# A change to a kernel

A Trainium2 kernel in raw Bass. Each change is traced through the code before it is run; then its result is given, and at the end why.

## The inputs

From the reference program:

~~~python
D_MODEL = 1024
BATCH = 1
SEQ = 512
DEPTH = 1
RMS_EPS = 1e-6
NEG_INF = -1e30
S5_WIDTH = D_MODEL // 2
S5_GROUP = 16
S5_GROUPS = S5_WIDTH // S5_GROUP
S5_STATE = 64
N_Q_HEADS = 16
N_KV_HEADS = 4
HEAD_DIM = 64
Q_PER_KV = N_Q_HEADS // N_KV_HEADS
WINDOW = 128
ATTN_BLOCK = 128
N_BUCKETS = 32
MAX_DISTANCE = 128
PEER_HEADS = 8
PEER_KEY_DIM = 128
N_SUB_KEYS = 128
N_EXPERTS = N_SUB_KEYS * N_SUB_KEYS
PEER_TOPK = 16
PEER_TOKEN_BLOCK = 128
Q_WIDTH = N_Q_HEADS * HEAD_DIM
KV_WIDTH = N_KV_HEADS * HEAD_DIM
GATE_WIDTH = 2 * D_MODEL
IN_WIDTH = S5_WIDTH + Q_WIDTH + 2 * KV_WIDTH + GATE_WIDTH
DEPTH_2 = 2
A_HEADS = 4
A_QK_DIM = 64
A_V_DIM = 2 * A_QK_DIM
B_Q_HEADS = 8
B_KV_HEADS = 2
B_HEAD_DIM = 64
BAND_BLOCK = 128
C_HEADS = 4
C_Q_RANK = 384
C_KV_RANK = 256
C_NOPE_DIM = 128
C_ROPE_DIM = 64
C_V_DIM = 128
ROPE_THETA = 10000.0
Q_BLOCK = 128
MIX_WIDTH = 512
N_BRANCH = 3
D_FF = 2816
EPS = 1e-6
NEG_INF_2 = -1e30
A_QK_COLS = A_HEADS * 2 * A_QK_DIM
def setup_inputs(seed=0):
    out = dict(first_inputs(seed))
    for name, value in second_inputs(seed + 1).items():
        if name != "x":
            out[name + "_2"] = value
    return out
def setup_inputs(seed=0):
    import zlib
    import numpy as np
    out = dict(_drawn_inputs(seed))
    spreads = {}
    factors = {'ln1_g': 7.16,
     'b_gate': 8.0,
     's5_lambda_re': 8.0,
     's5_log_step': 2.674,
     's5_b_re': 3.605,
     's5_b_im': 3.636,
     's5_c_re': 3.603,
     's5_c_im': 3.57,
     'q_norm_g': 8.0,
     'k_norm_g': 8.0,
     'rel_bias_table': 5.329,
     'attn_sinks': 8.0,
     'ln2_g': 8.0,
     'peer_w_query': 2.982,
     'peer_sub_keys': 2.987,
     'peer_u': 3.305,
     'peer_v': 2.954,
     'b_gate_2': 8.0,
     'b_sinks_2': 25.291,
     'c_q_norm_2': 8.0,
     'c_kv_norm_2': 8.0,
     'a_subln_2': 4.993,
     'ffn2_norm_2': 4.389}
    for name, (base, spread) in spreads.items():
        noise = np.random.default_rng([zlib.crc32(name.encode()), seed]).standard_normal(out[name].shape)
        drawn = base * np.exp(spread * noise) if base else spread * noise
        out[name] = __import__('jax').numpy.asarray(drawn.astype(out[name].dtype))
    for name, factor in factors.items():
        out[name] = (out[name] * factor).astype(out[name].dtype)
    return out
~~~

## The kernel

This version passes the check below. Parts that the changes do not touch are left out, as marked.

~~~python
from contextlib import ExitStack
import numpy as np
import concourse.bass as bass
from concourse import mybir
F32 = mybir.dt.float32
F32R = mybir.dt.float32r
U32 = mybir.dt.uint32
ALU = mybir.AluOpType
ACT = mybir.ActivationFunctionType
AX = mybir.AxisListType
P = 128
T = 512
# ... lines 13 to 24 left out
AH, BH = 4, 8
C_SCALE = 192.0 ** -0.5
# ... lines 27 to 33 left out
def whole(n, k):
    return [[(0, k)] for _ in range(n)]
STAGES_1 = {
    "u": whole(4, 8), "q": whole(8, 8), "k": whole(4, 8), "v": whole(2, 8), "gate_s": whole(8, 8), "glu": whole(8, 4),
    "br_s": whole(8, 4), "gate_a": whole(8, 8), "br_a": whole(8, 8), "out": whole(8, 8), "query": whole(8, 8),
}
FFN_UP, FFN_DOWN = whole(2 * FF, 8), [list(W2_PARTS) for _ in range(8)]
# ... lines 41 to 48 stand in the diff
HI_STAGES = ("in_b", "in_c", "ukv", "uv", "out")
BESIDE_S5 = [("q", j) for j in range(8)] + [("k", j) for j in range(4)] + [("v", j) for j in range(2)] + [("gate_s", j) for j in range(8)]
BEFORE_S5 = 5
def beside_s5(step):
    if step == 0:
        return BESIDE_S5[:BEFORE_S5]
# ... lines 55 to 68 left out
        self.tiles = len(self.loads)
# ... lines 70 to 82 left out
AT_L, TILES_L, CHUNKS_L = places(STAGES_L, 0)
# ... lines 84 to 89 left out
class Signal:
    def __init__(self, sem, before, per):
        self.sem, self.before, self.per = sem, before, per
    def at(self, n, l, extra=0):
        if l is None:
            return n + extra
        if l is END:
            return self.before + DEPTH * self.per + n + extra
        return l * self.per + (self.before + n) + extra
# ... lines 99 to 102 left out
def build(nc, d):
    ctx = ExitStack()
    with ctx:
        base = (nc.sbuf_base + 511) // 512 * 512
        top = [base]
        def at(name, shape, dt, offset):
            return nc.alloc_sbuf_tensor_at(name, shape, dt, offset=offset)
# ... lines 110 to 121 left out
        ones = sb("ones", [P, P])
        ident = sb("ident", [P, P])
# ... lines 124 to 132 left out
        rel_b = sb("rel_b", [P, 3 * P])
        rope_c = sb("rope_c", [P, T])
        rope_s = sb("rope_s", [P, T])
        stat = sb("stat", [P, 64])
        rstd = sb("rstd", [P, T])
        small = sb("small", [P, 8])
        tick, eps, warm = small[:, 0:4], small[:, 4:5], small[:, 5:6]
# ... lines 140 to 161 left out
        qk = a("qk", [P, 11, T])
        vt = a("vt", [P, NB, T])
# ... lines 164 to 173 left out
        vf = at("vf", [P, NB, T], F32, region + 4 * T * (11 + 4 + 12 + 16))
        craw = at("craw", [P, 5, T], F32, region + 4 * T * (11 + 4 + 12))
        chh = at("chh", [P, 5, T], F32R, region + 4 * T * 15)
# ... lines 177 to 221 left out
        xn = a("xn", [P, KD, T])
# ... lines 223 to 263 left out
        score, turn, total = bank[4:6], bank[6], bank[7]
        def sig(name, before, per):
            return Signal(ctx.enter_context(nc.semaphore(name)), before, per)
# ... lines 267 to 273 left out
        sq_ready = sig("sq_ready", 24, 33)
# ... lines 275 to 278 left out
        total_read = sig("total_read", 2 + 5 + 8, 3 + 4 + 4 + 4)
        full_ready = sig("full_ready", 8, 9)
        group_added = sig("group_added", 0, 2)
        group_sum = sig("group_sum", 0, AH + 2)
        group_root = sig("group_root", 0, AH + 2)
        hi_ready = sig("hi_ready", 24, 33)
# ... lines 285 to 288 left out
        xn_ready = sig("xn_ready", 24, 33)
        op_ready = sig("op_ready", 16, 22 * 2 + 8 + 3)
        scored = sig("scored", 32 + 32 + 20, 32 + 32 + 16)
# ... lines 292 to 319 left out
        s5_turn = sem("s5_turn")
        brow_ready = sem("brow_ready")
        p_pick = sem("p_pick")
        p_best = sem("p_best")
        p_exp = sem("p_exp")
        p_gate = sem("p_gate")
# ... lines 326 to 331 stand in the diff
        p_kept = sem("p_kept")
        p_mixed_half = sem("p_mixed_half")
        p_turn = sem("p_turn")
        p_added = sem("p_added")
        x_turned = sem("x_turned")
# ... lines 337 to 344 left out
        def read_at(at_, j, l, extra=0):
            b, k = chunk_bank(at_, j)
            return acc_read[b].sem, acc_read[b].at(k + 1, l, extra)
# ... lines 348 to 351 left out
        SUB_KEY_PARTS = [(0, 0, 1), (0, 1, 1), (0, 2, 2), (0, 4, 4)] + [(tc, h0, 4) for tc in range(1, NB) for h0 in (0, 4)]
        ONE_AHEAD = {"xn": -KD, "sq": -KD, "added": 1 - KD}
        batch_work = [work[:, n, :] for n in range(4)] + [pt[:, 0, :]]
# ... lines 355 to 357 left out
        BATCH_C, BANKS_C = [[0, 1, 2], [3, 4]], [total, turn]
# ... lines 359 to 362 left out
        def p_tile_b(i):
            return [work[:, 0, :], work[:, 1, :], work[:, 2, :], work[:, 3, :], qk[:, 6, :], qk[:, 7, :]][i % 6]
        def item_1(i):
            pair, rest = divmod(i, 4)
            g, m = divmod(rest, 2)
            return 2 * pair + m, g
        def item_b(i):
            pair, rest = divmod(i, 2 * NB)
# ... lines 371 to 376 stand in the diff
                self.n = start
            def __getitem__(self, key):
                return self.n.get(key, 0)
            def next(self, key, k=1):
                self.n[key] = self.n.get(key, 0) + k
                return self.n[key]
# ... lines 383 to 390 left out
        def _(sp):
            for n in range(2):
                half = slice(n * KD // 2, (n + 1) * KD // 2)
                sp.dma_start(x[:, half, :], d["xT"].rearrange("(k p) t -> p k t", p=P)[:, half, :]).then_inc(x_loaded[n], 16)
            sp.dma_start(c1[:], d["cols1"]).then_inc(c1_loaded, 16)
            def load(n, l, source, nblk, extra=0):
# ... lines 397 to 400 left out
                sp.dma_start(raw[:, slot, 0:nblk * P], source).then_inc(w_loaded[slot], 16)
# ... lines 402 to 418 left out
                stage1(s, src)
            stage1("gate_a", "w8_1")
            sp.wait_ge(*read_at(AT_1["br_s"], 7, None))
            sp.dma_start(x[:], d["xT"].rearrange("(k p) t -> p k t", p=P)).then_inc(x_back, 16)
            for s in ("br_a", "out", "query"):
# ... lines 424 to 438 stand in the diff
                    with sp.Fori(0, 11) as i:
                        for j in range(4):
                            if up == "up1" and j == 2:
                                sp.wait_ge(p_mixed, NB * PICKS - 2)
                            load(a_.tile0 + j, l, rows_of("w8_l", base_row("w8_l", r + j) + i * (4 * P)), 8, i * 4)
                    per["w8_l"] += 44
                    a_, r = AT_L[down], per["w2_l"]
                    with sp.Fori(0, 2) as i:
                        for j in range(4):
                            for n, (k0, k1) in enumerate(W2_PARTS):
# ... lines 449 to 470 left out
        def _(gp):
            gp.memset(ones[:], 1.0).then_inc(made, 1)
            gp.memset(tick[:], 0.0).then_inc(made, 1)
            gp.memset(eps[:], EPS).then_inc(made, 1)
# ... lines 475 to 482 left out
            def split(n, l, nblk, extra=0, turns=0, behind_fetch=0):
# ... lines 484 to 498 left out
                else:
                    gp.drain()
# ... lines 501 to 562 left out
        def _(pe):
            def linear(at_, j, l, operand, ready=None, extra=(0, 0), share=(0, 1)):
                b, k_use = chunk_bank(at_, j)
                if share[0] == 0 and (l is not None or k_use > 0):
                    pe.wait_ge(acc_read[b].sem, acc_read[b].at(k_use, l, extra[1]))
                last = at_.chunks[j][-1][1] - 1
                for n, (k0, k1) in enumerate(at_.chunks[j]):
                    tile = at_.tile0 + at_.first[j] + n
                    slot = (tile if l is None else TILES_1 + tile) % RING
                    if share[0] == 0:
                        pe.wait_ge(w_split.sem, w_split.at(tile + 1, l, extra[0]))
                    step = (k1 - k0) // share[1] if share[1] > 1 else k1 - k0
                    for k in range(k0 + share[0] * step, k0 + (share[0] + 1) * step):
                        if ready and j == 0:
                            signal, first = ready
                            pe.wait_ge(signal.sem, signal.at(first + k + 1, l))
                        c = slice((at_.block(j) + k - k0) * P, (at_.block(j) + k - k0 + 1) * P)
                        ah, al = operand(k)
                        pe.matmul(bank[b][:], wh[:, slot, c], ah, start=k == 0, stop=False)
                        pe.matmul(bank[b][:], wh[:, slot, c], al, start=False, stop=False)
                        mm = pe.matmul(bank[b][:], wl[:, slot, c], ah, start=False, stop=k == last)
                    if share[0] == share[1] - 1:
                        mm.then_inc(product.sem, 1)
# ... lines 586 to 602 left out
            def normed(k):
# ... lines 604 to 620 left out
                    pe.wait_ge(sq_ready.sem, sq_ready.at(use.next("sq"), l))
# ... lines 622 to 631 left out
            def batch(norms, banks, l):
                for g, tiles_ in enumerate(norms):
                    for k in tiles_:
                        pe.wait_ge(sq_ready.sem, sq_ready.at(use.next("sq"), l))
                        mm = pe.matmul(banks[g][:], ones[:], batch_work[k], start=k == tiles_[0], stop=k == tiles_[-1])
                    mm.then_inc(group_sum.sem, 1)
# ... lines 638 to 678 left out
            def values(n, l, src, at_, j0):
                for f in range(n):
                    pe.wait_ge(*read_at(at_, j0 + f, l))
                    turn_tile(src(f), l)
# ... lines 683 to 709 left out
            pe.wait_ge(total_read.sem, total_read.at(use["total"], None))
# ... lines 711 to 763 left out
            def values_1(i):
# ... lines 765 to 769 left out
                for n in range(2):
                    qb = 2 * g + n
# ... lines 772 to 778 left out
            for j in range(0, pairs + 6, 2):
                if j < pairs:
# ... lines 781 to 783 left out
                    for n in range(2):
                        qb = 2 * g + n
                        nk = min(qb + 1, 2)
                        k0 = (qb + 1 - nk) * P
# ... lines 788 to 815 left out
            def sub_key_scores(n):
                tc, h0, heads = SUB_KEY_PARTS[n]
# ... lines 818 to 857 left out
            for k in range(KD):
                if k == KD // 2:
                    pe.wait_ge(*read_at(query, 4, None))
                    pe.wait_ge(*read_at(query, 5, None))
# ... lines 862 to 875 left out
            pe.wait_ge(*read_at(query, 6, None))
            pe.wait_ge(*read_at(query, 7, None))
# ... lines 878 to 898 left out
            with pe.Fori(0, DEPTH) as l:
# ... lines 900 to 923 left out
                for s in range(18):
                    if s < 16:
                        h, qb = divmod(s, NB)
                        for m in range(2):
                            if s > 0:
                                pe.wait_ge(score_read.sem, score_read.at(2 * s + m - 1, l))
                            pe.matmul(score[m][:], qk[64 * m:64 * m + 64, h, qb * P:(qb + 1) * P],
                                                qk[64 * m:64 * m + 64, 4 + h, :], start=True, stop=True).then_inc(scored.sem, 1)
# ... lines 932 to 949 left out
                pe.wait_ge(total_read.sem, total_read.at(use["total"], l))
                linear(AT_L["in_b0"], 1, l, normed, share=(1, 2))
                batch(BATCH_A, BANKS_A, l)
                for j in range(2, 4):
                    linear(AT_L["in_b0"], j, l, normed)
                a0 = use["xn"]
# ... lines 956 to 964 stand in the diff
                    qb = item_b(i)[1]
                    pe.wait_ge(prob_ready.sem, prob_ready.at(16 + i + 1, l))
                    turn_tile(p_tile_b(i), l, min(qb + 2, NB) - max(qb - 1, 0))
                def values_b(i):
                    h, qb = item_b(i)
                    r = 64 * (h % 2)
                    lo_, hi_ = max(qb - 1, 0), min(qb + 2, NB)
                    if i % 8 == 0:
# ... lines 973 to 979 stand in the diff
                        mm.then_inc(summed.sem, 1)
                for s in range(0, items_b + 6, 2):
                    if s < items_b:
                        if s > 1:
                            pe.wait_ge(score_read.sem, score_read.at(32 + s, l))
                        h, qb = item_b(s)
                        lo_, hi_ = max(qb - 1, 0), min(qb + 2, NB)
# ... lines 987 to 993 stand in the diff
                        turn_b(s - 4)
                    if s < items_b:
                        linear(AT_L["gate_b"], s // 4, l, normed, share=(s // 2 % 2, 2))
                    if 4 <= s < items_b + 4:
                        turn_b(s - 3)
                        values_b(s - 4)
# ... lines 1000 to 1020 stand in the diff
                value_linear(AT_L["uv"], 0, l, lambda k: (chh[:, 3 + k, :], chl[:, 3 + k, :]))
                pe.wait_ge(op_ready.sem, op_ready.at(use.next("op", 3), l))
                t_base = use["turn"]
                for s in range(18):
                    if s < 16 and s % 2 == 0:
                        h, qb = item_c(s)
# ... lines 1027 to 1030 left out
                        for m in range(2):
                            r = 64 * m
                            pe.matmul(score[m][:], qk[r:r + 64, 4 + h // 2, qb * P:(qb + 1) * P], qk[r:r + 64, 10, :],
                                      start=False, stop=True).then_inc(scored.sem, 1)
# ... lines 1035 to 1056 left out
        def _(act):
            use = Counter()
            def inverse_root(dst, sums, width):
                act.activation(dst, sums, ACT.Ln, bias=eps[:], scale=1.0 / width)
                act.drain()
                return act.activation(dst, dst, ACT.Exp, scale=-0.5)
            def norm(n, l, source, ready, width, hi, beside):
                for k in range(n):
# ... lines 1065 to 1068 left out
                    act.activation(work[:, use["sqbuf"] % 2, :], source(k), ACT.Square).then_inc(sq_ready.sem, 1)
# ... lines 1070 to 1073 left out
                if use["xn"] > 0:
                    act.wait_ge(xn_ready.sem, xn_ready.at(use["xn"], l))
                act.wait_ge(summed.sem, summed.at(use.next("total"), l))
                act.activation(rstd[:], total[:], ACT.Sqrt, bias=eps[:], scale=1.0 / width).then_inc(total_read.sem, 1)
                beside[n]()
                for k in range(n):
                    full, dst = hi(k)
                    act.wait_ge(full_ready.sem, full_ready.at(use.next("xn"), l))
                    act.activation(dst, full, ACT.Copy).then_inc(hi_ready.sem, 1)
            def high_and_square(k, l, gain, ready, warmed=True):
                act.wait_ge(*ready)
                act.activation(xh[:, k, :], x[:, k, :], ACT.Copy, scale=gain).then_inc(hi_ready.sem, 1)
# ... lines 1086 to 1088 left out
                act.activation(work[:, k % 2, :], x[:, k, :], ACT.Square).then_inc(sq_ready.sem, 1)
# ... lines 1090 to 1094 left out
            def root(l):
                act.wait_ge(summed.sem, summed.at(use.next("total"), l))
                inverse_root(rstd[:], total[:], D).then_inc(total_read.sem, 1)
            def token_root(l):
                act.wait_ge(turned.sem, turned.at(use.next("turn"), l))
                inverse_root(v_scale, turn[:, 0:NB], D).then_inc(turn_read.sem, 1)
                act.drain()
            def read_values(at_, j0, l, scaled):
                act.wait_ge(*whole_at(at_, j0 + NB - 1, l))
                for tb in range(NB):
                    b, _k = chunk_bank(at_, j0 + tb)
                    act.activation(vt[:, tb, :], bank[b][:], ACT.Copy, scale=v_scale[:, tb:tb + 1] if scaled else 1.0).then_inc(acc_read[b].sem, 1)
            def batch(norms, banks, l, source, ready, width, hi):
                act.wait_ge(xn_ready.sem, xn_ready.at(use["xn"], l))
                for k in sum(norms, []):
                    signal, count = ready(k)
                    act.wait_ge(signal, count)
                    act.activation(batch_work[k], source(k), ACT.Square).then_inc(sq_ready.sem, 1)
                for g, tiles_ in enumerate(norms):
                    act.wait_ge(group_sum.sem, group_sum.at(use["group"] + g + 1, l))
                    act.activation(batch_work[tiles_[0]], banks[g][:], ACT.Ln, bias=eps[:], scale=1.0 / width[g])
                act.drain()
                for tiles_ in norms:
                    root = batch_work[tiles_[0]]
                    act.activation(root, root, ACT.Exp, scale=-0.5).then_inc(group_root.sem, 1)
                use.next("group", len(norms))
                for k in sum(norms, []):
                    use.next("xn")
                    act.wait_ge(full_ready.sem, full_ready.at(use.next("full"), l))
                    act.activation(hi(k), source(k), ACT.Copy).then_inc(hi_ready.sem, 1)
# ... lines 1125 to 1131 left out
            def gate(at_, j, l, dst, bias):
# ... lines 1133 to 1194 left out
                    act.wait_ge(total_read.sem, total_read.at(use.next("total"), None))
# ... lines 1196 to 1233 left out
            for j in range(pairs + 5):
# ... lines 1235 to 1238 left out
                if j < pairs and j % 2 == 0:
                    act.wait_ge(max_ready.sem, max_ready.at(j // 2 + 1, None))
                    for i in (j, j + 1):
# ... lines 1242 to 1246 left out
                        act.activation(stat[:, 16 + c:18 + c], stat[:, c:c + 2], ACT.Exp,
                                       bias=c1[:, 48 + h:49 + h]).then_inc(exp_ready.sem, 1)
# ... lines 1249 to 1258 left out
            act.wait_ge(summed.sem, summed.at(use.next("total"), None))
# ... lines 1260 to 1281 left out
            for q in range(WINDOWS):
# ... lines 1283 to 1288 left out
                for g, size in enumerate(sizes):
# ... lines 1290 to 1296 left out
                    for n in range(n0, n0 + size):
                        if n >= DIAGS:
                            act.wait_ge(p_mixed, n - DIAGS + 1)
                        act.activation(diag[:, n % DIAGS, :], ident[:], ACT.Copy, scale=weight[:, n:n + 1]).then_inc(p_diag, 1)
# ... lines 1301 to 1313 left out
            with act.Fori(0, DEPTH) as l:
# ... lines 1315 to 1317 left out
                def gate_l(br, j, bias):
                    act.wait_ge(*read_at(AT_L[f"gate_{br}"], j, l))
                    act.activation(gates[:, j, :], gates[:, j, :], ACT.Tanh, bias=bias, scale=0.5).then_inc(gate_ready.sem, 1)
                def rounded(tile, l, extra=0, landed=0):
# ... lines 1322 to 1325 left out
                    act.activation(wh[:, slot, :], raw[:, rslot, :], ACT.Copy).then_inc(w_hi.sem, 1)
# ... lines 1327 to 1353 left out
                act.activation(cs[:, 40:42], cs[:, 40:42], ACT.Exp).then_inc(lam_exp.sem, 1)
# ... lines 1355 to 1368 left out
                batch(BATCH_A, BANKS_A, l, lambda k: oraw[:, k, :], lambda k: (total_read.sem, total_read.at(use["total"] - 3 + k, l)),
# ... lines 1370 to 1373 left out
                for s in range(items_b + 5):
                    if 4 <= s < items_b + 4:
                        i = s - 4
                        qb = item_b(i)[1]
                        w = (min(qb + 2, NB) - max(qb - 1, 0)) * P
                        copy_turn(pt[:, i % 2, 0:w], l, turn[:, 0:w])
                    if s < items_b and s % 2 == 0:
                        act.wait_ge(max_ready.sem, max_ready.at(16 + s // 2 + 1, l))
                        for i in (s, s + 1):
                            h, qb = item_b(i)
                            w = (min(qb + 2, NB) - max(qb - 1, 0)) * P
                            act.activation(p_tile_b(i)[:, 0:w], p_tile_b(i)[:, 0:w], ACT.Exp, bias=stat[:, i % 4:i % 4 + 1],
                                           accum_out=stat[:, 8 + i % 4:9 + i % 4])
                            act.activation(stat[:, 16 + i % 4:17 + i % 4], stat[:, i % 4:i % 4 + 1], ACT.Exp,
                                           bias=lc[:, LC["sink"] + h:LC["sink"] + h + 1]).then_inc(exp_ready.sem, 1)
                    if s >= 5 and s % 4 == 1:
                        m = (s - 5) // 4
# ... lines 1391 to 1398 stand in the diff
                for s in range(18):
                    if s < 16:
                        act.wait_ge(max_ready.sem, max_ready.at(32 + s + 1, l))
                        act.activation(work[:, s % 4, :], score[s % 2][:], ACT.Exp, bias=stat[:, s % 4:s % 4 + 1],
                                                    scale=C_SCALE, accum_out=stat[:, 8 + s % 4:9 + s % 4]).then_inc(exp_ready.sem, 1)
                    if 1 <= s <= 16:
                        h, qb = item_c(s - 1)
                        copy_turn(pt_c[h % 2][:, :, qb * P:(qb + 1) * P], l, turn[:].rearrange("p (b q) -> p b q", b=NB))
# ... lines 1407 to 1410 left out
                for j in range(KD):
                    act.wait_ge(mix_summed.sem, mix_summed.at(j + 1, l))
                    b, _k = chunk_bank(AT_L["br_c"], j)
                    act.activation(mixh[:, j, :], bank[b][:], ACT.Copy, scale=0.5).then_inc(mix_high.sem, 1)
# ... lines 1415 to 1429 left out
        def _(dve):
            use = Counter()
            settle = dve.drain
# ... lines 1433 to 1440 left out
            def norm(n, l, src, gain, emit):
                first = use["xn"]
                use.next("xn", n)
                for k in range(n + 1):
                    if k < n:
                        if k == 0:
                            dve.wait_ge(total_read.sem, total_read.at(use.next("total"), l))
# ... lines 1448 to 1450 left out
                        if k >= 2:
                            dve.wait_ge(xn_ready.sem, xn_ready.at(first + k - 1, l))
                        dve.scalar_tensor_tensor(emit(k)[0], src(k), gain(k), rstd[:], ALU.mult, ALU.mult).then_inc(full_ready.sem, 1)
                    if k >= 1:
                        full, hi, lo = emit(k - 1)
                        dve.wait_ge(hi_ready.sem, hi_ready.at(first + k, l))
                        dve.tensor_tensor(lo, full, f32(hi), ALU.subtract).then_inc(xn_ready.sem, 1)
                settle()
            def batch(norms, l, full, gain, hi, lo):
                first = use["xn"]
                flat = sum(norms, [])
                use.next("xn", len(flat))
                for n in range(len(flat) + 1):
                    if n < len(flat):
                        k = flat[n]
                        g = [k in tiles_ for tiles_ in norms].index(True)
                        if k == norms[g][0]:
                            dve.wait_ge(group_root.sem, group_root.at(use.next("group"), l))
                        dve.scalar_tensor_tensor(full(k), full(k), gain(k), batch_work[norms[g][0]], ALU.mult, ALU.mult).then_inc(full_ready.sem, 1)
                    if n >= 1:
                        k = flat[n - 1]
                        dve.wait_ge(hi_ready.sem, hi_ready.at(first + n, l))
                        dve.tensor_tensor(lo(k), full(k), f32(hi(k)), ALU.subtract).then_inc(xn_ready.sem, 1)
                settle()
            def low_and_add(k, l, gain):
                dve.wait_ge(hi_ready.sem, hi_ready.at(use.next("xn"), l))
                dve.scalar_tensor_tensor(xl[:, k, :], x[:, k, :], gain, f32(xh[:, k, :]), ALU.mult, ALU.subtract).then_inc(xn_ready.sem, 1)
                n = use.next("sq")
                if k > 0:
                    dve.wait_ge(sq_ready.sem, sq_ready.at(n, l))
# ... lines 1481 to 1484 left out
            def readout(at_, j, l, op, extra=(0, 0), times=1):
                dve.wait_ge(*whole_at(at_, j, l, extra[0]))
                b, _k = chunk_bank(at_, j)
                op(bank[b][:]).then_inc(acc_read[b].sem, 1)
# ... lines 1489 to 1607 left out
            dve.wait_ge(summed.sem, summed.at(use.next("total"), None))
# ... lines 1609 to 1659 left out
                    dve.wait_ge(summed.sem, summed.at(use.next("total"), None))
# ... lines 1661 to 1663 left out
            def key_norm(j):
                root = qk_work[2 + j % 2]
# ... lines 1666 to 1669 left out
            for j in range(4):
# ... lines 1671 to 1674 left out
                readout(AT_1["glu"], 2 * j, None,
                        lambda ps, t_=t_, j=j: dve.scalar_tensor_tensor(t_, work[:, j % 2, :], 1.0, ps, ALU.add, ALU.mult))
# ... lines 1677 to 1683 left out
            for j in range(8):
                dve.wait_ge(*read_at(AT_1["gate_s"], j, None))
                readout(AT_1["br_s"], j, None,
                        lambda ps, j=j: dve.scalar_tensor_tensor(mix1[:, j, :], gate_s[:, j, :], 1.0, ps, ALU.add, ALU.mult))
# ... lines 1688 to 1694 left out
            for t in range(pairs // 2 + 3):
                if t < pairs // 2:
                    c = 4 * (t % 2)
                    for i in (2 * t, 2 * t + 1):
# ... lines 1699 to 1701 left out
                        for n in range(2):
                            k0 = P if g == 0 and n == 0 else 2 * n * P
# ... lines 1704 to 1721 left out
                    dve.wait_ge(summed.sem, summed.at(use.next("total"), None))
# ... lines 1723 to 1737 left out
            for j in range(8):
                dve.wait_ge(*read_at(AT_1["gate_a"], j, None))
                readout(AT_1["br_a"], j, None,
                        lambda ps, j=j: dve.scalar_tensor_tensor(work[:, 2 + j % 2, :], gate1[:, j, :], 1.0, ps, ALU.add, ALU.mult))
# ... lines 1742 to 1750 left out
            dve.wait_ge(total_read.sem, total_read.at(use.next("total"), None))
# ... lines 1752 to 1884 left out
            with dve.Fori(0, DEPTH) as l:
                use = Counter()
                def rstd_ready():
                    dve.wait_ge(total_read.sem, total_read.at(use.next("total"), l))
                def scaled(dst, scale=None):
                    if scale is None:
                        return lambda ps: dve.tensor_tensor(dst, ps, rstd[:], ALU.mult)
                    return lambda ps: dve.scalar_tensor_tensor(dst, ps, scale, rstd[:], ALU.mult, ALU.mult)
# ... lines 1893 to 1916 left out
                def branch(br, first):
                    for j in range(8):
                        dve.wait_ge(gate_ready.sem, gate_ready.at("abc".index(br) * KD + j + 1, l))
                        g_ = gates[:, j, :]
                        if first:
                            readout(AT_L[f"br_{br}"], j, l,
                                    lambda ps, j=j, g_=g_: dve.scalar_tensor_tensor(mix[:, j, :], g_, 1.0, ps, ALU.add, ALU.mult))
# ... lines 1924 to 1939 left out
                    if br == "c":
                        mix_rest(KD - 1)
                        settle()
                        for j in (KD - 2, KD - 1):
                            b, _k = chunk_bank(AT_L["br_c"], j)
                            dve.memset(stat[:, 55 + j:56 + j], 0.0).then_inc(acc_read[b].sem, 1)
                    settle()
                def mix_rest(j):
                    b, _k = chunk_bank(AT_L["br_c"], j)
                    dve.wait_ge(mix_high.sem, mix_high.at(j + 1, l))
                    dve.scalar_tensor_tensor(mix_low(j), bank[b][:], 0.5, f32(mixh[:, j, :]), ALU.mult, ALU.subtract).then_inc(op_ready.sem, 1)
                def head_out(c):
                    dve.wait_ge(summed.sem, summed.at(use.next("total"), l))
                    split(total[:], oh[:, c, :], ol[:, c, :]).then_inc(total_read.sem, 1)
                def add_squares(k):
                    for g, tiles_ in enumerate(BATCH_C):
                        if k not in tiles_:
                            continue
                        n = use.next("sq")
                        if k > tiles_[0]:
                            dve.wait_ge(sq_ready.sem, sq_ready.at(n, l))
                            ins = dve.tensor_tensor(batch_work[tiles_[0]], batch_work[tiles_[0]], batch_work[k], ALU.add)
                            if k == tiles_[-1]:
                                ins.then_inc(group_added.sem, 1)
                            else:
                                settle()
# ... lines 1966 to 1981 left out
                dve.memset(stat[:, 62:63], 0.0).then_inc(lam_ready.sem, 1)
                dve.memset(stat[:, 61:62], 0.0).then_inc(cols_ready.sem, 1)
# ... lines 1984 to 1992 left out
                for s in range(18):
                    if s < 16:
                        h, qb = divmod(s, NB)
                        w0 = (2 * s) % 4
                        bias = dist_a[:, (3 - qb) * P:(3 - qb) * P + T]
                        for m in range(2):
                            dve.wait_ge(scored.sem, scored.at(2 * s + m + 1, l))
# ... lines 2000 to 2017 left out
                    if s > 1 and s % 4 == 1:
                        dve.wait_ge(summed.sem, summed.at(use.next("total"), l))
                        dve.tensor_copy(oraw[:, (s - 2) // 4, :], total[:]).then_inc(total_read.sem, 1)
                    if s >= 2 and s % 2 == 0 and s <= 16:
                        gate_sum("a", s // 2 - 1)
                settle()
                for j in range(2):
                    readout(AT_L["in_b0"], j, l, scaled(qk[:, j, :], 0.125))
                use.next("sq", 4)
                batch(BATCH_A, l, lambda k: oraw[:, k, :], lambda k: cs[:, 44:45], lambda k: oh[:, k, :], lambda k: ol[:, k, :])
# ... lines 2028 to 2035 stand in the diff
                    qb = item_b(i)[1]
                    return max(qb - 1, 0), min(qb + 2, NB)
                for t in range(items_b // 2 + 3):
                    if t < items_b // 2:
                        for i in (2 * t, 2 * t + 1):
                            h, qb = item_b(i)
                            lo_, hi_ = keys_b(i)
# ... lines 2043 to 2049 stand in the diff
                            dve.tensor_reduce(stat[:, i % 4:i % 4 + 1], p_tile_b(i)[:, 0:w], AX.X, ALU.max, negate=True)
                        settle()
                        h = item_b(2 * t)[0]
                        m = stat[:, 2 * (t % 2):2 * (t % 2) + 2]
                        dve.tensor_tensor(m, m, cs[:, 72 + h:74 + h], ALU.min).then_inc(max_ready.sem, 1)
                    if t >= 6 and (t - 6) % 4 == 0:
                        head_out((t - 6) // 4)
                    if 1 <= t < items_b // 2 + 1:
# ... lines 2058 to 2060 left out
                        dve.tensor_tensor(r_, stat[:, 8 + c:10 + c], stat[:, 16 + c:18 + c], ALU.add)
                        settle()
                        dve.reciprocal(r_, r_)
                        settle()
                        for i in (2 * t - 2, 2 * t - 1):
                            lo_, hi_ = keys_b(i)
                            p_ = p_tile_b(i)[:, 0:(hi_ - lo_) * P]
                            dve.tensor_scalar(p_, p_, r_[:, i % 2:i % 2 + 1], None, ALU.mult).then_inc(prob_ready.sem, 1)
                    if t >= 2 and t % 2 == 0 and t <= 16:
# ... lines 2070 to 2079 stand in the diff
                    settle()
                    dve.tensor_tensor(dst, qk[:, 6, :], qk[:, 7, :], ALU.add).then_inc(op_ready.sem, 1)
# ... lines 2082 to 2097 stand in the diff
                    readout(AT_L["ukv"], j, l, copy_to(qk[:, 6 + j, :]))
                settle()
                for s in range(18):
                    if s < 16:
                        dve.wait_ge(scored.sem, scored.at(64 + s + 1, l))
                        m = stat[:, s % 4:s % 4 + 1]
                        dve.tensor_reduce(m, score[s % 2][:], AX.X, ALU.max, negate=True)
# ... lines 2105 to 2118 left out
            dve.wait_ge(total_read.sem, total_read.at(1, END))
            for k in range(KD):
                dve.scalar_tensor_tensor(xn_out[:, k, :], x[:, k, :], fin[:, k:k + 1], rstd[:], ALU.mult, ALU.mult).then_inc(out_ready, 1)
C1 = {"ln1": 64, "ln2": 72, "b_gate": 80, "s5_d": 96, "qg": 100, "kg": 101}
LC = {"ffn1": 0, "mix": 8, "ffn2": 16, "b_gate": 24, "subln": 48, "cq": 49, "ckv": 52, "sink": 54, "lam_init": 62, "rest": 63, "lam": 64}
def tiles(w, cols=None):
    w = w if cols is None else w[:, cols]
    k, n = w.shape
    return w.reshape(k // P, P, n // P, P).transpose(2, 1, 0, 3).reshape(n // P * P, k)
# ... lines 2128 to 2132 left out
def columns(v):
    return v.reshape(-1, P).T
def same_rows(v):
    return np.broadcast_to(v.reshape(1, -1), (P, v.size))
def layout(i):
# ... lines 2138 to 2142 left out
    q0, k0, v0, g0 = 512, 1536, 1792, 2048
# ... lines 2144 to 2159 left out
        for half in range(2):
# ... lines 2161 to 2168 left out
    bucket = np.where(dd < 16, dd, np.minimum(large, 31))
    hot = ((np.arange(32)[:, None] == bucket[None]) & ok[None]).astype(f)
    a["tabs"] = np.concatenate([g("rel_bias_table"), hot], axis=1)
    a["nmask"] = np.broadcast_to(np.where(ok, f(0), f(NEG))[None], (HEADS1, 3 * P))
    a["sk"] = g("peer_sub_keys")[0].transpose(1, 3, 0, 2).reshape(P, PEER_H, SUBK)
    a["peer_uv"] = np.concatenate([g("peer_u")[0], g("peer_v")[0]], axis=1)
# ... lines 2175 to 2193 stand in the diff
        uq += [side_by_side(tiles(np.concatenate([u[:, h, 0:128] for h in range(4)] + pe_[0:2] + ps_[0:2] + pe_[2:4] + ps_[2:4], axis=1)), 2)]
        kv = g("c_w_ukv_2")[l]
        ukv += [side_by_side(tiles(np.concatenate([kv[:, h, 0:128] for h in range(4)], axis=1)), 4)]
        uv += [value_tiles(np.concatenate([kv[:, h, 128:] for h in range(4)], axis=1), 2)]
# ... lines 2198 to 2204 stand in the diff
    a["fin"] = columns(g("final_norm_2"))
    a["ident"] = np.eye(P, dtype=f)
    a["halves"] = np.kron(np.eye(2, dtype=f), np.ones((64, 64), f))
    q = np.arange(P)[:, None]
    a["dist_a"] = np.abs(q - (np.arange(7 * P)[None] - 3 * P)).astype(f)
    rel = np.abs(np.arange(3 * P)[None] - P - q)
    a["rel_b"] = np.where(rel <= P, rel, 3e32).astype(f)
    inv = (f(10000.0) ** (-np.arange(0, 64, 2, dtype=f) / f(64))).astype(f)
    ang = (np.arange(T, dtype=f)[None] * inv[:, None]).astype(f)
    a["rope_c"] = np.tile(np.cos(ang), (4, 1)).astype(f)
    a["rope_s"] = np.tile(np.concatenate([-np.sin(ang), np.sin(ang)]), (2, 1)).astype(f)
# ... lines 2216 to 2229 left out
~~~

## The check

Each version is built for the chip and then run in the instruction-level simulator with its race detector on. The run must end, and the outputs must be finite and agree with the reference within bounds. A version can fail by a data race, a semaphore race, a deadlock, NaN or inf, wrong values, a read of memory that it has not written, or a refusal by the build. The simulator fills memory that was never written with NaN and refuses most reads of bytes that still belong to an earlier tile.

## Change 1, to the kernel above

~~~diff
--- before.py
+++ after.py
@@ -41,8 +41,8 @@
 STAGES_L = {
     "up1": FFN_UP, "down1": FFN_DOWN,
     "in_a": whole(12, 8), "gate_a": whole(8, 8), "in_b0": whole(4, 8), "br_a": whole(8, 4),
-    "in_b": whole(3, 8), "gate_b": whole(8, 8), "br_b": whole(8, 4),
-    "in_c": whole(7, 8), "uq": whole(8, 3), "ukv": whole(4, 2), "uv": [[(0, 8)], [], [], []], "gate_c": whole(8, 8), "br_c": whole(8, 4),
+    "in_b": whole(2, 8), "gate_b": whole(8, 8), "br_b": whole(8, 4),
+    "in_c": [[(0, 4), (4, 8)]] * 2 + whole(4, 8), "uq": whole(8, 3), "ukv": whole(4, 2), "uv": [[(0, 8)], [], [], []], "gate_c": whole(8, 8), "br_c": whole(8, 4),
     "out": whole(8, 8), "up2": FFN_UP, "down2": FFN_DOWN,
 }
 FFN_HI = 2 * FF + 8 * len(W2_PARTS) - RING
@@ -326,6 +326,8 @@
         high_written = sig("high_written", 2, 2 * RING)
         x_half_read = sem("x_half_read")
         fetched = {r: sem(f"fetched_{r}") for r in FIRST_ROWS}
+        keys_turned = sig("keys_turned", 0, 1)
+        keys_folded = sig("keys_folded", 0, 1)
         p_dot = sem("p_dot")
         p_diag = sem("p_diag")
         p_mixed = sem("p_mixed")
@@ -371,6 +373,9 @@
             qb, m = divmod(rest, 2)
             return 2 * pair + m, qb
         item_c = item_b
+        fold = qk[:, 9, 0:P]
+        def head_b(h):
+            return h // 2 + BH // 2 * (h % 2)
         pt_c = (pt, oraw)
         class Counter:
             def __init__(self, **start):
@@ -424,15 +429,16 @@
                 stage1(s, "w8_1")
             sp.wait_ge(p_mixed, RAW_FREE)
             per = {"w8_l": 0, "w2_l": 0, "w4_l": 0, "uq_l": 0, "ukv_l": 0, "uv_l": 0}
-            total_rows = {"w8_l": 2 * 44 + 12 + 7 + 7 + 24 + 8, "w2_l": 16, "w4_l": 24, "uq_l": 4, "ukv_l": 1, "uv_l": 1}
+            total_rows = {"w8_l": 2 * 44 + 12 + 6 + 6 + 24 + 8, "w2_l": 16, "w4_l": 24, "uq_l": 4, "ukv_l": 1, "uv_l": 1}
             with sp.Fori(0, DEPTH) as l:
                 def base_row(name, r):
                     return l * (total_rows[name] * P) + r * P
                 def stage_l(stage, source):
                     a_ = AT_L[stage]
                     for n, (k0, k1) in enumerate(a_.loads):
-                        r = per[source]
-                        per[source] += 1
+                        if k0 == 0:
+                            r = per[source]
+                            per[source] += 1
                         load(a_.tile0 + n, l, rows_of(source, base_row(source, r), k1 * P, k0 * P), k1 - k0)
                 def ffn(up, down):
                     a_, r = AT_L[up], per["w8_l"]
@@ -956,9 +962,9 @@
                 use.next("xn", 4)
                 for j in range(8):
                     linear(AT_L["br_a"], j, l, pair(oh, ol), (xn_ready, a0))
-                for j in range(3):
+                for j in range(2):
                     linear(AT_L["in_b"], j, l, normed)
-                values(1, l, lambda f: vf[:, f, :], AT_L["in_b"], 2)
+                values(1, l, lambda f: vf[:, f, :], AT_L["in_b"], 1)
                 items_b = BH * NB
                 t_base = use["turn"]
                 def turn_b(i):
@@ -973,7 +979,7 @@
                         wait_total(l)
                     pe.wait_ge(turn_read.sem, turn_read.at(t_base + i + 1, l))
                     for b in range(hi_ - lo_):
-                        mm = pe.matmul(total[r:r + 64, qb * P:(qb + 1) * P], vt[:, lo_ + b, (h // 4) * 64:(h // 4) * 64 + 64],
+                        mm = pe.matmul(total[r:r + 64, qb * P:(qb + 1) * P], vt[:, lo_ + b, r:r + 64],
                                        pt[:, i % 2, b * P:(b + 1) * P],
                                        start=b == 0, stop=b == hi_ - lo_ - 1)
                     if i % 8 == 7:
@@ -987,7 +993,7 @@
                         for m in range(2):
                             r = 64 * m
                             pe.matmul(score[m][:, 0:(hi_ - lo_) * P], qk[r:r + 64, h // 2, qb * P:(qb + 1) * P],
-                                      qk[r:r + 64, 4 + h // 4, lo_ * P:hi_ * P], start=True, stop=True).then_inc(scored.sem, 1)
+                                      qk[r:r + 64, 4, lo_ * P:hi_ * P], start=True, stop=True).then_inc(scored.sem, 1)
                     if s >= 6:
                         values_b(s - 5)
                     if 4 <= s < items_b + 4:
@@ -1000,21 +1006,26 @@
                 t0 = use["total"] - 4
                 for j in range(8):
                     linear(AT_L["br_b"], j, l, pair(oh, ol), (total_read, t0))
-                for j in range(5):
+                def squares_c(g):
+                    pe.wait_ge(group_added.sem, group_added.at(g + 1, l))
+                    pe.matmul(BANKS_C[g][:], ones[:], batch_work[BATCH_C[g][0]], start=True, stop=True).then_inc(group_sum.sem, 1)
+                for j in range(4):
                     linear(AT_L["in_c"], j, l, normed)
+                use.next("sq", 5)
+                pe.wait_ge(total_read.sem, total_read.at(use["total"], l))
+                squares_c(0)
+                linear(AT_L["in_c"], 4, l, normed)
                 linear(AT_L["in_c"], 5, l, normed, share=(0, 2))
                 pe.wait_ge(turn_read.sem, turn_read.at(use["turn"], l))
-                pe.wait_ge(total_read.sem, total_read.at(use["total"], l))
-                use.next("sq", 5)
-                for g, tiles_ in enumerate(BATCH_C):
-                    pe.wait_ge(group_added.sem, group_added.at(g + 1, l))
-                    pe.matmul(BANKS_C[g][:], ones[:], batch_work[tiles_[0]], start=True, stop=True).then_inc(group_sum.sem, 1)
+                squares_c(1)
                 linear(AT_L["in_c"], 5, l, normed, share=(1, 2))
-                linear(AT_L["in_c"], 6, l, normed)
                 a0 = use["xn"]
                 use.next("xn", 5)
                 for j in range(8):
                     linear(AT_L["uq"], j, l, pair(chh, chl), (xn_ready, a0))
+                    if j == 1:
+                        pe.wait_ge(keys_turned.sem, keys_turned.at(1, l))
+                        pe.matmul(BANKS_C[0][:], fold, qk[:, 6, :], start=True, stop=True).then_inc(keys_folded.sem, 1)
                 for j in range(4):
                     linear(AT_L["ukv"], j, l, lambda k: (chh[:, 3 + k, :], chl[:, 3 + k, :]),
                            (xn_ready, a0 + 3))
@@ -1391,8 +1402,28 @@
                         gate_l("b", m, cs[:, 56 + m:57 + m])
                 skip_total(4)
                 rounded_stage("in_c")
-                batch(BATCH_C, BANKS_C, l, lambda k: craw[:, k, :], lambda k: read_at(AT_L["in_c"], k, l), [384, 256],
-                      lambda k: chh[:, k, :])
+                def squares_c(k):
+                    act.wait_ge(*read_at(AT_L["in_c"], k, l))
+                    act.activation(batch_work[k], craw[:, k, :], ACT.Square).then_inc(sq_ready.sem, 1)
+                def root_c(g, width):
+                    root = batch_work[BATCH_C[g][0]]
+                    act.wait_ge(group_sum.sem, group_sum.at(use.next("group"), l))
+                    act.activation(root, BANKS_C[g][:], ACT.Ln, bias=eps[:], scale=1.0 / width)
+                    act.drain()
+                    act.activation(root, root, ACT.Exp, scale=-0.5).then_inc(group_root.sem, 1)
+                def high_c(g):
+                    for k in BATCH_C[g]:
+                        use.next("xn")
+                        act.wait_ge(full_ready.sem, full_ready.at(use.next("full"), l))
+                        act.activation(chh[:, k, :], craw[:, k, :], ACT.Copy).then_inc(hi_ready.sem, 1)
+                act.wait_ge(xn_ready.sem, xn_ready.at(use["xn"], l))
+                for k in range(4):
+                    squares_c(k)
+                root_c(0, 384)
+                squares_c(4)
+                high_c(0)
+                root_c(1, 256)
+                high_c(1)
                 rounded_stage("ukv")
                 rounded_stage("uv")
                 read_values(AT_L["uv"], 0, l, False)
@@ -2028,8 +2059,8 @@
                 for j in range(2, 4):
                     readout(AT_L["in_b0"], j, l, scaled(qk[:, j, :], 0.125))
                 branch("a", True)
-                for j in range(3):
-                    readout(AT_L["in_b"], j, l, scaled(qk[:, 4 + j, :] if j < 2 else vf[:, 0, :]))
+                for j in range(2):
+                    readout(AT_L["in_b"], j, l, scaled(qk[:, 4, :] if j == 0 else vf[:, 0, :]))
                 settle()
                 items_b = BH * NB
                 def keys_b(i):
@@ -2043,7 +2074,7 @@
                             w = (hi_ - lo_) * P
                             c0 = (lo_ - qb + 1) * P
                             dve.wait_ge(scored.sem, scored.at(32 + i + 1, l))
-                            dve.scalar_tensor_tensor(p_tile_b(i)[:, 0:w], rel_b[:, c0:c0 + w], -(2.0 ** -(h + 1)), score[i % 2][:, 0:w],
+                            dve.scalar_tensor_tensor(p_tile_b(i)[:, 0:w], rel_b[:, c0:c0 + w], -(2.0 ** -(head_b(h) + 1)), score[i % 2][:, 0:w],
                                                      ALU.mult, ALU.add).then_inc(score_read.sem, 1)
                         settle()
                         for i in (2 * t, 2 * t + 1):
@@ -2070,10 +2101,11 @@
                         gate_sum("b", (t - 2) // 2)
                 settle()
                 branch("b", False)
-                for j in range(5):
+                for half in range(2):
+                    dve.tensor_tensor(fold[:, half * 64:half * 64 + 64], ident[:, 0:64], ident[:, 64:P], ALU.add)
+                for j in range(4):
                     readout(AT_L["in_c"], j, l, scaled(craw[:, j, :]))
                     add_squares(j - 1)
-                add_squares(4)
                 def rotate(at_, j, dst):
                     readout(at_, j, l, lambda ps: dve.tensor_tensor(qk[:, 6, :], ps, rope_c[:], ALU.mult))
                     readout(at_, j + 1, l, lambda ps: dve.tensor_tensor(qk[:, 7, :], ps, rope_s[:], ALU.mult))
@@ -2082,16 +2114,22 @@
                     settle()
                 c_gain = lambda k: lcol("cq", k) if k < 3 else lcol("ckv", k - 3)
                 c_parts = (lambda k: craw[:, k, :]), c_gain, (lambda k: chh[:, k, :]), (lambda k: chl[:, k, :])
-                readout(AT_L["in_c"], 5, l, lambda ps: dve.tensor_tensor(qk[:, 6, :], ps, rope_c[:], ALU.mult))
                 batch(BATCH_C[0:1], l, *c_parts)
-                readout(AT_L["in_c"], 6, l, lambda ps: dve.tensor_tensor(qk[:, 7, :], ps, rope_s[:], ALU.mult))
-                settle()
-                dve.tensor_tensor(qk[:, 6, :], qk[:, 6, :], qk[:, 7, :], ALU.add)
+                readout(AT_L["in_c"], 4, l, scaled(craw[:, 4, :]))
+                add_squares(3)
+                add_squares(4)
+                def turn_keys(ps):
+                    dve.tensor_tensor(qk[0:64, 6, :], ps[0:64, :], rope_c[0:64, :], ALU.mult)
+                    return dve.tensor_tensor(qk[64:P, 6, :], ps[64:P, :], rope_s[64:P, :], ALU.mult)
+                readout(AT_L["in_c"], 5, l, turn_keys)
+                settle()
+                dve.memset(stat[:, 62:63], 0.0).then_inc(keys_turned.sem, 1)
                 batch(BATCH_C[1:2], l, *c_parts)
-                dve.tensor_tensor(qk[:, 10, :], qk[:, 6, :], rstd[:], ALU.mult).then_inc(op_ready.sem, 1)
-                settle()
                 for j in range(4):
                     readout(AT_L["uq"], j, l, copy_to(qk[:, j, :]))
+                    if j == 1:
+                        dve.wait_ge(keys_folded.sem, keys_folded.at(1, l))
+                        dve.tensor_tensor(qk[:, 10, :], BANKS_C[0][:], rstd[:], ALU.mult).then_inc(op_ready.sem, 1)
                 for j in range(2):
                     rotate(AT_L["uq"], 4 + 2 * j, qk[:, 4 + j, :])
                 for j in range(4):
@@ -2175,19 +2213,20 @@
     w8, w2, w4, uq, ukv, uv, cols2 = [], [], [], [], [], [], []
     pairs = np.arange(2 * FF * P).reshape(2, FF, P).transpose(1, 0, 2).reshape(-1)
     swap = np.concatenate([np.arange(32, 64), np.arange(32)])
+    side = np.arange(BH).reshape(2, BH // 2).T.reshape(-1)
+    heads = (64 * side[:, None] + np.arange(64)).reshape(-1)
     for l in range(DEPTH):
         w = g("w_in_2")[l]
         o = np.cumsum([0, 512, 512, 512, 512, 128, 128, 384, 256, 64])
-        bk = np.concatenate([np.tile(np.arange(o[4] + 64 * h, o[4] + 64 * h + 64), 2) for h in range(2)])
-        kr, krs = np.tile(np.arange(o[8], o[9]), 2), np.tile(o[8] + swap, 2)
+        kr = np.concatenate([np.arange(o[8], o[9]), o[8] + swap])
         gate = g("w_gate_2")[l].reshape(D, 3, D)
         w8 += [tiles(g("ffn1_w13_2")[l], pairs),
                tiles(w[:, o[0]:o[2]]), value_tiles(w[:, o[2]:o[3]], 2), tiles(gate[:, 0]),
-               tiles(w[:, o[3]:o[4]]), tiles(w, bk), tiles(w[:, o[5]:o[6]]), tiles(gate[:, 1]),
-               tiles(w[:, o[6]:o[8]]), tiles(w, kr), tiles(w, krs), tiles(gate[:, 2]),
+               tiles(w[:, o[3]:o[4]], heads), tiles(w[:, o[4]:o[6]]), tiles(gate[:, 1]),
+               tiles(w[:, o[6]:o[8]]), tiles(w, kr), tiles(gate[:, 2]),
                tiles(g("w_out_2")[l]), tiles(g("ffn2_w13_2")[l], pairs)]
         w2 += [tiles(g("ffn1_w2_2")[l]), tiles(g("ffn2_w2_2")[l])]
-        w4 += [tiles(g("w_branch_2")[l][n]) for n in range(3)]
+        w4 += [tiles(g("w_branch_2")[l][n][heads if n == 1 else slice(None)]) for n in range(3)]
         u = g("c_w_uq_2")[l]
         pe_ = [u[:, h, 128:] for h in range(4)]
         ps_ = [u[:, h, 128 + swap] for h in range(4)]
@@ -2198,7 +2237,7 @@
         lam_init = 0.8 - 0.6 * np.exp(-0.3 * l)
         cols2.append(np.concatenate([
             columns(g("ffn1_norm_2")[l]), columns(g("mix_norm_2")[l]), columns(g("ffn2_norm_2")[l]), columns(g("b_gate_2")[l]),
-            columns(g("a_subln_2")[l]), columns(g("c_q_norm_2")[l]), columns(g("c_kv_norm_2")[l]), same_rows(g("b_sinks_2")[l]),
+            columns(g("a_subln_2")[l]), columns(g("c_q_norm_2")[l]), columns(g("c_kv_norm_2")[l]), same_rows(g("b_sinks_2")[l][side]),
             np.full((P, 1), lam_init, f), np.full((P, 1), 1.0 - lam_init, f), same_rows(g("a_lambda_2")[l])], axis=1))
     a["w8_l"], a["w2_l"], a["w4_l"] = np.concatenate(w8), np.concatenate(w2), np.concatenate(w4)
     a["uq_l"], a["ukv_l"], a["uv_l"], a["cols2"] = np.concatenate(uq), np.concatenate(ukv), np.concatenate(uv), np.concatenate(cols2 + [columns(g("final_norm_2"))], axis=1)
~~~

### Trace

1. The diff, in order.
- STAGES_L: `in_b` 3 to 2 chunks. `in_c` 7 whole chunks to 6, the first two cut in (0,4),(4,8).
- New semaphores `keys_turned`, `keys_folded`, one increment per layer each.
- New `fold` = `qk[:, 9, 0:P]`, and `head_b`.
- SP: `total_rows` 7+7 to 6+6; a row advances only at `k0 == 0`.
- PE, branch b: values from chunk 1, `vt[..., r:r+64]`, key tile `qk[.., 4, ..]`.
- PE, branch c: `squares_c(0)` into `total` after chunk 3, `squares_c(1)` into `turn` between the halves of chunk 5; fold matmul into `total` after uq chunk 1.
- ACT: `batch(BATCH_C...)` replaced by `squares_c`, `root_c`, `high_c` in a new order.
- DVE: `in_b` readouts, the slope, the fold build, the order of `in_c` readouts and batches, `turn_keys`, and the `qk[:, 10, :]` product.
- layout: heads permuted in query columns, branch rows and sinks; `kr` is one 128-column tile.

2. Tile and row counts. Tiles before: 3 + 7 = 10. After: 2 + (2·2 + 4) = 10, so the layer's tile total and the tiles that ACT rounds for `HI_STAGES` stay the same. Rows: `in_b0` 4 + `in_b` 2 = 6; `in_c` has loads (0,4),(4,8),(0,4),(4,8) and four (0,8), with six at `k0 == 0`, so 6 rows. The layout gives 4 + 2 and 640/128 + 1 = 6. They agree. In `linear`, part (4,8) uses column `block(j) + k - k0`, which starts at block(j). `places` is left out, so the packing itself cannot be read.

3. Are heads and keys still paired? `side` = [0,4,1,5,2,6,3,7]. Position h=3 has `head_b` = 1 + 4 = 5, and side[3] = 5. Odd positions are heads 4 to 7, which use key head 1; `w[:, o[4]:o[6]]` puts key head 1 in rows 64 to 127 of tile 4, and `qk[r:r+64, 4, ...]` reads those. `vt[.., r:r+64]` is value head h%2. Sinks use `[side]` and branch rows use `heads`. The pairing is consistent.

4. Fixed semaphore counts. `sq_ready`, `hi_ready` and `xn_ready` need 5 from branch c: ACT squares k=0..3 and 4, `high_c` gives 3+2, and the DVE batches give 3+2. `full_ready` 3+2 keeps 9 with branch a. `group_sum` 2, `group_root` 2, `op_ready` 1 + two rotates = 3. All totals hold.

5. The fold path. The key tile has rows 0-63 times cos and rows 64-127 (swapped columns) times sin. `fold[p, c]` is 1 where p ≡ c mod 64, so the matmul adds the two halves into both halves of the output. `rope_s[64:P]` repeats the first 64 rows through `np.tile(..., (2, 1))`, so the sine rows match. DVE reads a single PSUM operand. The write to `total` waits `keys_turned`, which comes after the DVE's wait on `group_root` for group 0, hence after ACT's Ln read of `total`. The later write of `total` follows PE's wait on three `op_ready`, one of them attached to the DVE read. That bank is ordered.

6. PE in branch c. It issues chunks 0-3, `squares_c(0)`, chunk 4, half of 5, `squares_c(1)`, the other half, then uq. `squares_c(0)` waits `group_added` 1, given by `add_squares(2)` at j=3 of the DVE loop `for j in range(4)`. That needs ACT's squares of 0..2, which need readouts 0..2. This start runs.

7. Now ACT against DVE, in issue order after that.
ACT:
 a. `squares_c(0..3)`: needs readouts 0..3, done by the DVE loop.
 b. `root_c(0, 384)`: needs `group_sum` 1, from PE; then gives `group_root` 1.
 c. `squares_c(4)`: `act.wait_ge(*read_at(AT_L["in_c"], 4, l))`.
 d. `high_c(0)`: waits `full_ready`, copies, increments `hi_ready`.
DVE:
 a. readouts 0..3.
 b. `batch(BATCH_C[0:1], l, *c_parts)`.
 c. `readout(AT_L["in_c"], 4, l, scaled(craw[:, 4, :]))`.
Can ACT pass its step c before DVE passes step b? `read_at` asks for `acc_read[b].at(k + 1, l)`, the count that includes the reading of chunk 4. The only reader of chunk 4 is the readout in DVE step c.

8. Does DVE's batch need anything from ACT after its step b? Running `batch` for [0,1,2]: at n=0 it waits `group_root` (met), writes `full(0)` and increments `full_ready`. At n=1 it writes `full(1)`, then `dve.wait_ge(hi_ready.sem, hi_ready.at(first + 1, l))`. With `first` = 12 in the layer (8 for the mix norm, 4 for batch a), this wants the 13th `hi_ready` of the layer. ACT's 12 earlier ones belong to those norms. The 13th is the first copy in `high_c(0)`, ACT step d, behind step c.

9. So DVE waits for `hi_ready` 13 inside its step b; ACT waits for `acc_read` of chunk 4 in its step c, which DVE gives only in its own step c. Could another increment release ACT? Chunk 4's bank next gets an increment from a later chunk's reader, and all such readers sit behind these two points, on DVE or on ACT. Could another increment release DVE? `hi_ready` is incremented by ACT, stuck at step c. The Trainium skill's "Trainium Architecture" page describes each engine as having its own instruction stream, synchronised only through semaphores, and nothing in these lines lets a wait be overtaken within a stream. The earlier ACT `batch` waited for all five readouts before any root, and the earlier DVE code made all five readouts before any batch; that order carried no such cycle.

10. Remaining places. PE computes chunk 4 and the first half of 5, then stands at `squares_c(1)`, since `group_added` 2 needs `add_squares(4)`, after DVE's step c. GpSimd and SP run on until the ring fills. `fold` is written after `settle()` of `branch("b", False)` and read behind `keys_turned`. No earlier fault shows in the printed lines.

11. Weighing. The cycle between ACT's `squares_c(4)` and DVE's first `hi_ready` wait in `batch(BATCH_C[0:1])` does not depend on timing and is met in the first trip of the layer loop. The layout, bank and count changes hold as far as printed. The forecast is that the run stops in branch c with ACT, DVE and PE waiting for ever.

Verdict before the run: it deadlocks (chance of passing: 3 in 100).

### Result

The version deadlocked.

~~~text
DeadlockException: Deadlock detected!
simulate(): machine quiescent with 41 timeline(s) still parked — deadlock:
  core 0 I-1179: parked on SemWait { wait: SyncWait { sync_type: semaphore, id: 103, ant_name: Some("w_split"), wait_mode: sem_ge_reg, wait_value: None, wait_reg: Some("SP_tmp_1176") }, receive_overhead_ns: 0 }
  core 0 I-13127: parked on SemWait { wait: SyncWait { sync_type: semaphore, id: 116, ant_name: Some("group_added"), wait_mode: sem_ge_reg, wait_value: None, wait_reg: Some("PE_tmp_13124") }, receive_overhead_ns: 29 }
  core 0 I-18809: parked on SemWait { wait: SyncWait { sync_type: semaphore, id: 107, ant_name: Some("acc_read2"), wait_mode: sem_ge_reg, wait_value: None, wait_reg: Some("Activation_tmp_18806") }, receive_overhead_ns: 8 }
  core 0 I-18811: parked on DeviceAcq
~~~

## Trying a fix

Steps 7 to 9 found this cycle. ACT's `acc_read2` wait is `squares_c(4)`; PE's `group_added` wait is step 10's `squares_c(1)`. The rest of the message is cut. Putting `high_c(0)` first supplies `hi_ready` without chunk 4 and keeps DVE's order.

~~~diff
--- before.py
+++ after.py
@@ -1421,6 +1421,6 @@
                     squares_c(k)
                 root_c(0, 384)
+                high_c(0)
                 squares_c(4)
-                high_c(0)
                 root_c(1, 256)
                 high_c(1)
~~~

`high_c(0)` needs only `full_ready` increments that DVE's first batch gives, so that batch ends, chunk 4 is read, and `squares_c(4)`, `group_added` 2 and the second root follow. All counts stay. What remains is what the deadlock hid: the left-out packing of the cut `in_c` tiles, bank rotation with two chunks fewer, and the two-instruction read in `turn_keys`. The printed order of the fold holds, so passing is likelier than not. Chance of passing: 80 in 100.

The patched version passed the check.

The run confirms that with `high_c(0)` before `squares_c(4)` the cycle is gone, and that nothing it hid fails the check; the patched version was not run on a chip. The patch cures the fault. It gives up only squaring chunk 4 ahead of group 0's three copies. By the code, DVE could instead read chunk 4 before its first batch; no run tried that. No part of the change is undone.

## Why change 1 failed

The rule is that two in-order streams must not each stand at an unmet wait and hold, behind it, the only increment that can end the other's wait; matching totals do not prevent this. It follows from step 9's reading of the Trainium skill's "Trainium Architecture" page. Before the change, ACT rooted nothing until all five readouts were in, and DVE made all five before any batch. A chip would hang too (not run): the skill's "Debugging Trainium Hangs" page lists unsatisfiable semaphore waits as a cause.

The trace in hindsight. The forecast was right, and by the real cause. Steps 7 to 9 decided it, and they hold. Recounted: 8 + 4 = 12 earlier `hi_ready` increments in the layer, `group_added` first given by `add_squares(2)` at j=3, ten tiles before and after, six rows. The message fits the ACT and PE waits; DVE's is inferred, and the printed lines do not name the layer trip. The patched version, which differs from the failing one only in this order, supports what the trace found on head order, rows, counts and the fold. The tile packing in step 2 rested on `places`, which is left out.

To carry over. When a batched exchange between two engines is cut into groups and interleaved with other work, write both engines' waits and increments side by side in issue order. Check that neither waits for something that the other issues only after a wait on an increment which the first issues later than its own wait, even where all totals still agree.
